# A change to a kernel

A Trainium2 kernel in raw Bass. Each change is traced through the code before it is run; then its result is given, and at the end why.

## The inputs

From the reference program:

~~~python
D_MODEL = 2048
BATCH = 1
SEQ = 256
DEPTH = 1
MEM_LEN = 256
CHUNK = 64
EPS = 1e-6
GLA_HEADS = 4
GLA_DK = D_MODEL // 16
GLA_DV = D_MODEL // 8
GLA_QK = GLA_HEADS * GLA_DK
GLA_V = GLA_HEADS * GLA_DV
GLA_RANK = 16
GLA_TAU = 16.0
GDN_HEADS = 8
GDN_DK = D_MODEL // 16
GDN_DV = D_MODEL // 16
GDN_QK = GDN_HEADS * GDN_DK
GDN_V = GDN_HEADS * GDN_DV
CONV_W = 4
XA_HEADS = 4
XA_DH = D_MODEL // 8
XA_W = XA_HEADS * XA_DH
N_BRANCH = 3
D_FF = ((8 * D_MODEL // 3 + 255) // 256) * 256
IN_SIZES = (GLA_QK, GLA_QK, GLA_V, GLA_RANK, GLA_V,
            2 * GDN_QK + GDN_V, GDN_HEADS, GDN_HEADS, GDN_V,
            XA_W, N_BRANCH * D_MODEL)
W_IN_COLS = sum(IN_SIZES)
kernel_name = "hybrid_gla_gdn_memxattn_macaron"
_drawn_inputs = setup_inputs
def setup_inputs(seed: int = 0) -> dict:
    key = jax.random.key(seed)
    ks = iter(list(jax.random.split(key, 40)))
    L = DEPTH
    def dense(shape, fan_in):
        return jax.random.normal(next(ks), shape, jnp.float32) * (fan_in ** -0.5)
    def gain(n):
        return 1.0 + 0.02 * jax.random.normal(next(ks), (L, n), jnp.float32)
    x = jax.random.normal(next(ks), (BATCH, SEQ, D_MODEL), jnp.float32)
    mem = jax.random.normal(next(ks), (BATCH, MEM_LEN, D_MODEL), jnp.float32)
    dt = jnp.exp(jax.random.uniform(next(ks), (L, GDN_HEADS), jnp.float32,
                                    jnp.log(1e-3), jnp.log(1e-1)))
    gdn_dt_bias = dt + jnp.log(-jnp.expm1(-dt))
    gdn_a_log = jnp.log(jax.random.uniform(next(ks), (L, GDN_HEADS), jnp.float32, 1.0, 16.0))
    return {
        "x": x,
        "mem": mem,
        "n_ffn1_pre": gain(D_MODEL),
        "w_ffn1_gu": dense((L, D_MODEL, 2 * D_FF), D_MODEL),
        "w_ffn1_down": dense((L, D_FF, D_MODEL), D_FF),
        "n_ffn1_post": gain(D_MODEL),
        "n_mix_pre": gain(D_MODEL),
        "w_in": dense((L, D_MODEL, W_IN_COLS), D_MODEL),
        "gla_w_lr2": dense((L, GLA_RANK, GLA_QK), GLA_RANK),
        "gla_b_lr": 0.1 * jax.random.normal(next(ks), (L, GLA_QK), jnp.float32),
        "gla_norm": gain(GLA_DV),
        "gdn_conv": dense((L, CONV_W, 2 * GDN_QK + GDN_V), CONV_W),
        "gdn_a_log": gdn_a_log,
        "gdn_dt_bias": gdn_dt_bias,
        "gdn_norm": gain(GDN_DV),
        "mem_norm": gain(D_MODEL),
        "w_mem_kv": dense((L, D_MODEL, 2 * XA_W), D_MODEL),
        "w_up_gla": dense((L, GLA_V, D_MODEL), GLA_V),
        "w_up_gdn": dense((L, GDN_V, D_MODEL), GDN_V),
        "w_up_xa": dense((L, XA_W, D_MODEL), XA_W),
        "w_out": dense((L, D_MODEL, D_MODEL), D_MODEL),
        "n_mix_post": gain(D_MODEL),
        "n_ffn2_pre": gain(D_MODEL),
        "w_ffn2_gu": dense((L, D_MODEL, 2 * D_FF), D_MODEL),
        "w_ffn2_down": dense((L, D_FF, D_MODEL), D_FF),
        "n_ffn2_post": gain(D_MODEL),
    }
def setup_inputs(seed=0):
    import zlib
    import numpy as np
    out = dict(_drawn_inputs(seed))
    spreads = {}
    factors = {'n_ffn1_pre': 2.868,
     'n_ffn1_post': 4.085,
     'gla_norm': 132.684,
     'gdn_norm': 132.445,
     'mem_norm': 29.717,
     'n_mix_post': 3.944,
     'n_ffn2_pre': 18.825,
     'n_ffn2_post': 93.76,
     'gla_b_lr': 2.807}
    for name, (base, spread) in spreads.items():
        noise = np.random.default_rng([zlib.crc32(name.encode()), seed]).standard_normal(out[name].shape)
        drawn = base * np.exp(spread * noise) if base else spread * noise
        out[name] = __import__('jax').numpy.asarray(drawn.astype(out[name].dtype))
    for name, factor in factors.items():
        out[name] = (out[name] * factor).astype(out[name].dtype)
    return out
~~~

## The kernel

This version passes the check below. Parts that the changes do not touch are left out, as marked.

~~~python
import math
import concourse.bass as bass
from concourse import mybir
from contextlib import ExitStack
D = 2048
SEQ = 256
P = 128
NT = SEQ // P
D_FF = ((8 * D // 3 + 255) // 256) * 256
CW = 512
UK = 2
RING = 4
LOOK = RING
EPS = 1e-6
GLA_H, GLA_DK, GLA_DV = 4, D // 16, D // 8
GLA_TAU = 16.0
GDN_H, GDN_D = 8, D // 16
XA_H, XA_D = 4, D // 8
GLA_QK, GLA_V, RANK = GLA_H * GLA_DK, GLA_H * GLA_DV, 16
GDN_W = GDN_H * GDN_D
XA_W = XA_H * XA_D
TAPS = 4
NEG = -1e30
IN_GQ = 0
IN_GK = IN_GQ + GLA_QK
IN_GV = IN_GK + GLA_QK
IN_LR = IN_GV + GLA_V
IN_GR = IN_LR + RANK
IN_DQ = IN_GR + GLA_V
IN_DK = IN_DQ + GDN_W
IN_DV = IN_DK + GDN_W
IN_B = IN_DV + GDN_W
IN_A = IN_B + GDN_H
IN_DZ = IN_A + GDN_H
IN_XQ = IN_DZ + GDN_W
IN_GATE = IN_XQ + XA_W
KT_D = D // P
KT_F = D_FF // P
KT_O = GLA_V // P
U_D, U_F, U_O = KT_D // UK, KT_F // UK, KT_O // UK
N_GU = D_FF // CW
NG = 4
PHASES = [("gu1", N_GU * 2 * U_D), ("down1", 4 * U_F), ("mem", 4 * U_D), ("proj", NG * 4 * U_D),
          ("gates0", 6 * U_D), ("up0", 6 * U_O), ("gates1", 6 * U_D), ("up1", 6 * U_O),
          ("out", 4 * U_D), ("gu2", N_GU * 2 * U_D), ("down2", 4 * U_F)]
CHUNKS = {"gu1": 2 * N_GU, "down1": 4, "mem": 4, "proj": 4 * NG, "gates0": 6, "up0": 6, "gates1": 6,
          "up1": 6, "out": 4, "gu2": 2 * N_GU, "down2": 4}
UB, QB = {}, {}
# ... lines 49 to 53 left out
N_UNITS = _u
STEP_AT = ([0, 1, None, 2, 3, 4, 5, None] + list(range(6, 26)) + [None, 26, None] + 32 * [None])
TAKE_AT = [U_D - 1, 2 * U_D - 1, STEP_AT.index(22) + 2, 4 * U_D - 1, 5 * U_D - 1, 6 * U_D - 1]
T_X, T_ACT1, T_MEM, T_U, T_M, T_H2, T_ACT2 = 0, 4, 15, 19, 23, 27, 31
R_X, R_MEM, R_D1, R_H1, R_OUT, R_H2, R_D2 = range(7)
LOADED = 48
NORMS = [(R_X, None), (R_MEM, None), (R_D1, None), (R_H1, None), (R_OUT, 0), (R_OUT, 1), (R_H2, None), (R_D2, 0), (R_D2, 1)]
SKEW = RING
SPLIT_SMALL = 20
ONCE = {"act_once": ("wsm_hi", "small_T_ready", "small_out", "tanh_b", "lrT_ready", "softplus", "exp_g", "exp_rest"),
        "pe_once": ("small_done", "small_rows", "lrT_done", "gsum_done"),
        "dve_once": ("wsm_lo", "beta", "a_bias", "softplus_sum", "logdecay", "g_out", "g_rest", "neg_beta")}
LOG_SCALE = -0.5 * math.log(GDN_D)
def hybrid_layer(nc, a, out, h_dram, mk_dram, mv_dram):
# ... lines 68 to 70 left out
    ALU = mybir.AluOpType
    ACT = mybir.ActivationFunctionType
    AXX = mybir.AxisListType.X
    ds = bass.ds
    with ExitStack() as ctx:
        def sb(name, shape, dt=fp32):
            return ctx.enter_context(nc.sbuf_tensor(name, shape, dt))
        def overlay(*groups):
            made = {}
            most, size = 0, {fp32: 4, f32r: 4}
            for group in groups:
                total = 0
                with ExitStack() as c:
                    for name, shape, dt in group:
                        made[name] = c.enter_context(nc.sbuf_tensor(name, shape, dt))
# ... lines 86 to 93 left out
        def sem(name):
            if name not in sems:
                sems[name] = ctx.enter_context(nc.semaphore(name))
            return sems[name]
        def once(name):
            for of, names in ONCE.items():
                if name in names:
                    return sem(of), names.index(name) + 1
# ... lines 102 to 136 left out
        ov = overlay(
            [("nat", [P, NT, D], fp32), ("res", [P, 2, NT, CW], fp32)],
            [("pr", [P, 4, NT, CW], fp32), ("yr", [P, 10, SEQ], fp32)],
            [("gates", [P, 6, NT, CW], fp32)])
        nat, res, pr, yr, gates = (ov[k] for k in ("nat", "res", "pr", "yr", "gates"))
        conv = yr[:, 0:6, :]
        rn = yr[:, 6:10, :].rearrange("p a b -> p (a b)")
# ... lines 144 to 152 left out
        def halves(v, l, h):
            return v.rearrange("p u (b h m) -> p u b h m", h=2, m=1 << l)[:, :, :, h, :]
# ... lines 155 to 159 left out
        masks = sb("masks", [P, 8, P])
        ident = masks[:, 0, :]
        ones = sb("ones", [P, P])
        tri = sb("tri", [P, P])
# ... lines 164 to 192 left out
        acc = ctx.enter_context(nc.psum_tensor("acc", [P, 2, NT, CW], fp32))
        mix = ctx.enter_context(nc.psum_tensor("mix", [P, 4, CW], fp32))
        def m4(b):
            return mix[:, b, :].rearrange("p (u n) -> p u n", n=P)
        def m2(b):
            return mix[:, b, :].rearrange("p (u n) -> p u n", n=SEQ)
        def units(w):
            return w.rearrange("(u k p) n -> u p k n", k=UK, p=P)
        w_gu = [units(a["w_ffn1_gu"][0]), units(a["w_ffn2_gu"][0])]
        w_dn = [units(a["w_ffn1_down"][0]), units(a["w_ffn2_down"][0])]
        w_in, w_kv, w_o = units(a["w_in"][0]), units(a["w_mem_kv"][0]), units(a["w_out"][0])
        w_up = [units(a[k][0]) for k in ("w_up_gla", "w_up_gdn", "w_up_xa")]
        tok = lambda v: v.rearrange("(t p) n -> p t n", p=P)
        x_v, mem_v, out_v = tok(a["x"][0]), tok(a["mem"][0]), tok(out[0])
        h_v = tok(h_dram)
        mk_v = mk_dram.rearrange("(k p) m -> p k m", p=P)
        mv_v = tok(mv_dram)
        hi_ready, lo_ready, unit_used = sem("hi_ready"), sem("lo_ready"), sem("unit_used")
        raw_full = [sem(f"raw_full{s}") for s in range(RING)]
        acc_out = [sem("acc_out0"), sem("acc_out1")]
        t_done, t_hi, t_lo = sem("t_done"), sem("t_hi"), sem("t_lo")
        def half_tiles(count):
            return 2 * count
        def at(base, i, per, j):
            return base + i * per + j
        def norm_at(k, t=None):
            return NORMS.index((k, t)) + 1
        def groups_done(eng, count):
            for name in ("gdn_lo", "gla_lo", "xa_lo"):
                eng.wait_ge(sem(name), count + 1)
        block = ctx.enter_context(nc.Block())
        @block.sync
        def _(sp):
            def load(n, j, pieces):
                s = j % RING
                if not isinstance(n, int) or n >= RING:
                    sp.wait_ge(lo_ready, n - RING + 1)
                col, left = 0, LOADED
                for src in pieces:
                    w = src.shape[-1]
                    inc = left if src is pieces[-1] else 16
                    left -= inc
                    sp.dma_start(raw[:, s, :, col:col + w], src).then_inc(raw_full[s], inc)
                    col += w
            def load_gu(f):
                def step(i):
                    for j in range(2 * U_D):
                        load(at(UB[f"gu{f + 1}"], i, 2 * U_D, j), j,
                             [w_gu[f][j % U_D][:, :, ds(i * CW + j // U_D * D_FF, CW)]])
                step(0)
                with sp.Fori(1, N_GU) as i:
                    step(i)
            def load_down(f):
                with sp.Fori(0, 2) as i:
                    for j in range(2 * U_F):
                        load(at(UB[f"down{f + 1}"], i, 2 * U_F, j), j,
                             [w_dn[f][j % U_F][:, :, ds(i * (2 * CW) + j // U_F * CW, CW)]])
            def load_gates(p):
                with sp.Fori(0, 2) as i:
                    for j in range(3 * U_D):
                        load(at(UB[f"gates{p}"], i, 3 * U_D, j), j,
                             [w_in[j % U_D][:, :, ds(i * CW + (IN_GATE + j // U_D * D + 2 * p * CW), CW)]])
            def load_up(p):
                with sp.Fori(0, 2) as i:
                    for j in range(3 * U_O):
                        load(at(UB[f"up{p}"], i, 3 * U_O, j), j,
                             [w_up[j // U_O][j % U_O][:, :, ds(i * CW + 2 * p * CW, CW)]])
            sp.dma_start(vec[0:KT_D, :], a["n_ffn1_pre"].rearrange("o (k p) -> (o k) p", p=P)).then_inc(sem("gain_in"), 16)
            load_gu(0)
            load_down(0)
            with sp.Fori(0, 2) as i:
                for j in range(2 * U_D):
                    load(at(UB["mem"], i, 2 * U_D, j), j, [w_kv[j % U_D][:, :, ds(i * CW + j // U_D * XA_W, CW)]])
            with sp.Fori(0, NG) as g:
                for j in range(4 * U_D):
                    cols = [[(IN_DQ, 256), (IN_DK, 256)], [(IN_DV, 256), (IN_DZ, 256)],
                            [(IN_GQ, 128), (IN_GK, 128), (IN_GV, 256)], [(IN_GR, 256), (IN_XQ, 256)]][j // U_D]
                    load(at(UB["proj"], g, 4 * U_D, j), j,
                         [w_in[j % U_D][:, :, ds(g * w + o, w)] for o, w in cols])
            load_gates(0)
            load_up(0)
            load_gates(1)
            load_up(1)
            with sp.Fori(0, 4) as i:
                for j in range(U_D):
                    load(at(UB["out"], i, U_D, j), j, [w_o[j][:, :, ds(i * CW, CW)]])
            load_gu(1)
            load_down(1)
            for t in range(NT):
                for c in range(4):
                    if t == 0:
                        sp.wait_ge(sem("h_first"), 4 + c + 1)
                    else:
                        sp.wait_ge(sem("h_ready"), 8 + c + 1)
                    sp.dma_start(out_v[:, t, c * CW:(c + 1) * CW], nat[:, t, c * CW:(c + 1) * CW]).then_inc(sem("out_stored"), 16)
            sp.wait_ge(sem("out_stored"), 8 * 16)
        @block.gpsimd
        def _(pl):
            made = [0]
            def const(ins):
                ins.then_inc(sem("consts"), 1)
                made[0] += 1
                pl.wait_ge(sem("consts"), made[0])
            def select(t, op, fill, base, pattern, mult):
                const(pl.affine_select(out=t, in_=t, compare_op=op, fill=fill, base=base,
                                       pattern=pattern, channel_multiplier=mult))
            const(pl.memset(ident, 0.0))
            select(ident, ALU.not_equal, 1.0, 0, [[-1, P]], 1)
            const(pl.memset(halfn[:, :], -0.5))
            const(pl.memset(cst[:, 0:1], EPS))
# ... lines 303 to 332 left out
            for dst, src in ((gnorm[:, :], a["gla_norm"].broadcast_to([P, GLA_DV])),
# ... lines 334 to 336 left out
                pl.dma_start(dst, src).then_inc(sem("small_in"), 16)
            def rsqrt(k, half=False, t=None):
                n = norm_at(k, t)
                ts = slice(0, NT) if t is None else slice(t, t + 1)
                pl.wait_ge(sem("norm_sum"), n)
                f = 4.0 if half else 1.0
                pl.tensor_scalar(rsw[:, k, ts], ssum[:, k, ts], f / D, f * EPS, ALU.mult, ALU.add).then_inc(sem("norm_mean"), 1)
                pl.wait_ge(sem("norm_mean"), n)
                pl.tensor_tensor(rs[:, k, ts], rsw[:, k, ts], halfn[:, ts], ALU.pow).then_inc(sem("norm_rs"), 1)
            def store_h(b, c):
                pl.wait_ge(sem("h_ready"), 4 * b + c + 1)
                pl.dma_start(h_v[:, :, c * CW:(c + 1) * CW], nat[:, :, c * CW:(c + 1) * CW]).then_inc(sem("h_stored"), 16)
            def fetch(c):
                if c == 0:
                    pl.wait_ge(unit_used, UB["mem"])
                if c >= 2:
                    pl.wait_ge(sem("h_ready"), c - 1)
                pl.dma_start(res[:, c % 2], x_v[:, :, c * CW:(c + 1) * CW]).then_inc(sem(f"res_in{c % 2}"), 16)
                pl.dma_start(post_a[:, c % 2], a["n_ffn1_post"][:, c * CW:(c + 1) * CW].broadcast_to([P, CW])).then_inc(sem(f"res_in{c % 2}"), 16)
            def fetch_block(b, post):
                pl.dma_start(block_post[b][:, :], post.broadcast_to([P, D])).then_inc(sem("post_in"), 16)
                pl.wait_ge(sem("h_stored"), 4 * b * 16)
                pl.dma_start(block_res[b][:, :, :], h_v).then_inc(sem("h_in"), 16)
# ... lines 360 to 387 left out
            with pl.Fori(0, NG) as g:
                groups_done(pl, g)
                pl.dma_start(mkh[:, :, :], mk_v[:, ds(g * 2, 2), :]).then_inc(sem("mkv_in"), 16)
                pl.dma_start(mvh[:, :, :], mv_v[:, :, ds(g * 256, 256)]).then_inc(sem("mkv_in"), 16)
                pl.dma_start(lr2g[:, :], a["gla_w_lr2"][0][:, ds(g * P, P)]).then_inc(sem("mkv_in"), 16)
                pl.memset(att[:, :, :, :], 0.0).then_inc(sem("att_zero"), 1)
                pl.wait_ge(sem("group_consts"), g * 3 + 3)
# ... lines 395 to 423 left out
        def _(pe):
# ... lines 425 to 437 left out
            def chunk(n0, j0, count, hi, lo, par, before, between=None, skip=0, skew=0):
                for j in range(skip, count - skew):
                    unit(n0 + j, j0 + j, hi, lo, UK * j, par, j == 0, j == count - 1, before)
                    if between is not None:
                        between(j0 + j)
# ... lines 443 to 479 left out
            def transposed(tq, src, pair, free=0):
                if not isinstance(tq, int) or tq - free > 0:
                    pe.wait_ge(t_lo, half_tiles(tq - free))
                v = mix[:, 2 * pair:2 * pair + 2, :].rearrange("p b (k s) -> p (b k) s", s=SEQ)
                for blk in range(4):
                    for t in range(NT):
                        ins = nc.tensor.transpose(v[:, blk, t * P:(t + 1) * P], src[:, t, blk * P:(blk + 1) * P], ident)
                ins.then_inc(t_done, 1)
            def gu(f, i, first):
                base, q = UB[f"gu{f + 1}"], QB[f"gu{f + 1}"] // 2
                def between(j):
                    if j == 2 and not first:
                        pe.wait_ge(acc_out[1], q + i)
                        transposed((T_ACT1, T_ACT2)[f] - 1 + i, nat[:, :, CW:2 * CW], 0)
                    if first and j < U_D - 1:
                        pe.wait_ge(t_lo, half_tiles((T_X, T_H2)[f]) + j + 2)
                    if first and f == 0 and j == U_D:
                        pe.wait_ge(sem("vecs_in"), 5 * 16)
                        nc.tensor.transpose(mix[:, 3, 0:4 * KT_D + 4], vec[:, :], ident[0:4 * KT_D + 4, 0:4 * KT_D + 4])
                        nc.tensor.transpose(mix[:, 3, P:P + TAPS * 24], convn[:, :],
                                            ident[0:TAPS * 24, 0:TAPS * 24]).then_inc(sem("vecT_done"), 1)
                if first:
                    front(f, q)
                    pe.wait_ge(t_lo, half_tiles((T_X, T_H2)[f]) + SKEW + 1)
                for half in range(2):
                    chunk(at(base, i, 2 * U_D, half * U_D), half * U_D, U_D, x_hi, x_lo, half, q + i, between,
                          skip=SKEW if first and half == 0 else 0)
            def first_rows(f, c):
                if f == 0:
                    pe.wait_ge(sem(f"x_in{c}"), 16)
                else:
                    pe.wait_ge(sem("h_first"), c + 1)
                v = mix[:, 2 * c:2 * c + 2, :].rearrange("p b (k s) -> p (b k) s", s=SEQ)
                for blk in range(4):
                    ins = nc.tensor.transpose(v[:, blk, 0:P], nat[:, 0, c * CW + blk * P:c * CW + (blk + 1) * P], ident)
                ins.then_inc(sem("first_done"), 1)
            def second_rows(f, c):
                if f == 0:
                    pe.wait_ge(sem(f"x_in{4 + c}"), 16)
                else:
                    pe.wait_ge(sem("h_ready"), 4 + c + 1)
                v = mix[:, 2 * c:2 * c + 2, :].rearrange("p b (k s) -> p (b k) s", s=SEQ)
                for blk in range(4):
                    ins = nc.tensor.transpose(v[:, blk, P:2 * P], nat[:, 1, c * CW + blk * P:c * CW + (blk + 1) * P], ident)
                ins.then_inc(t_done, 1)
            def norm_chunk(f, c):
                if f == 0:
                    pe.wait_ge(sem(f"x_in{c}"), 16)
                else:
                    pe.wait_ge(sem("h_ready"), 4 + c + 1)
                transposed((T_X, T_H2)[f] + c, nat[:, :, c * CW:(c + 1) * CW], c % 2, min(c, 1))
            def down(f):
                base, q = UB[f"down{f + 1}"], QB[f"down{f + 1}"] // 2
                def between(j):
                    if j == 2 and i == 0:
                        pe.wait_ge(acc_out[1], q)
                        transposed((T_ACT1, T_ACT2)[f] + N_GU - 1, nat[:, :, CW:2 * CW], 0)
                    if f == 0 and i == 0 and j in (3, 8, 13, 18):
                        c = (j - 3) // 5
                        pe.wait_ge(sem(f"mem_in{c % 2}"), 16 * (c // 2 + 1))
                        transposed(T_MEM + c, res[:, c % 2], c % 2)
                    if i == 0 and j == U_F - 3:
                        pe.wait_ge(t_lo, half_tiles((T_ACT1, T_ACT2)[f] + N_GU))
# ... lines 543 to 593 left out
            def mixer_steps(slot, g):
# ... lines 595 to 640 left out
                if j == 6:
                    need("vb_ready")
                    for h in range(2):
                        for t in range(NT):
# ... lines 645 to 647 left out
                            nc.tensor.matmul(m4(0)[:, u, :], kt, qt, start=True, stop=True)
                            ins = nc.tensor.transpose(m4(1)[:, u, :], kt, ident)
                    ins.then_inc(sem("kk_done"), 1)
                    need("prob_ready")
                    for mt in range(2):
                        for t in range(NT):
                            ins = nc.tensor.transpose(m2(3)[:, mt, t * P:(t + 1) * P], prob[:, t, mt * P:(mt + 1) * P], ident)
                    ins.then_inc(sem("xa_pT"), 1)
                if j == 7:
                    need("l_ready")
                    for u in range(4):
                        ins = nc.tensor.transpose(m4(0)[:, u, :], lmat[:, u, :], ident)
                    ins.then_inc(sem("ux_done"), 1)
                    need("probT_ready")
# ... lines 662 to 666 left out
                for l in range(1, 7):
                    if j == 6 + 2 * l:
                        need("xt_ready", g * 6 + l)
                        need("lleft_ready", g * 6 + l)
                        for h in range(2):
                            two = slice(2 * h, 2 * h + 2)
                            nc.tensor.matmul(m4(0)[:, h, :], lleft[l - 1][:, h * P:(h + 1) * P], halves(xinv[:, two, :], l, 1),
                                             start=True, stop=True)
                            ins = nc.tensor.transpose(m4(2)[:, h, :], xleft[:, h, :], ident)
                        ins.then_inc(sem("ux_done"), 1)
                    if j == 7 + 2 * l:
# ... lines 678 to 684 left out
                if j == 9:
                    need("xa_lo", g + 2)
                    pe.wait_ge(acc_out[0], qp + g * 2 + 2)
                    for b in range(2):
                        for t in range(NT):
                            ins = nc.tensor.transpose(m2(3)[:, b, t * P:(t + 1) * P], pr[:, 2, t, b * P:(b + 1) * P], ident)
                    ins.then_inc(sem("gla_in"), 1)
                if j == 10:
                    need("gqk_ready")
                    nc.tensor.matmul(mix[:, 3, 0:SEQ], lr2g[:, :], lrT[:, :], start=True, stop=True).then_inc(sem("gla_lr"), 1)
                for n in range(4):
                    if j == 13 + 2 * n:
# ... lines 697 to 699 left out
                        for li in range(2):
                            for t in range(NT):
                                cols = slice(t * P, (t + 1) * P)
                                k_, q_ = (ge[:, li, cols], gq[:, li, cols]) if n or li else (gqk[:, 1, cols], gqk[:, 0, cols])
                                ins = nc.tensor.matmul(m4(3)[:, 2 * li + t, :], k_, q_, start=True, stop=True)
# ... lines 705 to 720 left out
                if j == 22:
# ... lines 722 to 724 left out
                    nc.tensor.matmul(m2(3)[:, 0, :], att[:, 0, 0, :], v[:, 0], start=True, stop=True)
                    nc.tensor.matmul(m2(3)[:, 1, :], att[:, 0, 1, :], v[:, 1], start=True, stop=False)
                    nc.tensor.matmul(m2(3)[:, 1, :], attx, v[:, 0], start=False, stop=True).then_inc(sem("gla_o"), 1)
                if j == 22:
                    need("wT_ready")
                    need("state_ready")
                    for h in range(2):
                        nc.tensor.matmul(m4(0)[:, h, :], xinv[:, 2 * h + 1, :], vb[:, 2 * h + 1, :], start=True, stop=False)
                        ins = nc.tensor.matmul(m4(0)[:, h, :], wTn[:, h, :], state[:, h, :], start=False, stop=True)
                    ins.then_inc(sem("gdn_v1"), 1)
                if j == 23:
                    need("vn_ready", g * 2 + 2)
                    for h in range(2):
                        nc.tensor.matmul(m4(2)[:, 2 * h, :], attnT[:, 2 * h, :], vnew[:, 2 * h, :], start=True, stop=True)
                        nc.tensor.matmul(m4(2)[:, 2 * h + 1, :], attnT[:, 2 * h + 1, :], vnew[:, 2 * h + 1, :], start=True, stop=False)
                        ins = nc.tensor.matmul(m4(2)[:, 2 * h + 1, :], qe[:, h, :], state[:, h, :], start=False, stop=True)
                    ins.then_inc(sem("gdn_o"), 1)
                if j == 26:
                    need("ggo_ready")
                    for b in range(2):
                        for t in range(NT):
                            ins = nc.tensor.transpose(m2(3)[:, b, t * P:(t + 1) * P], ggo[:, t, b * P:(b + 1) * P], ident)
                    ins.then_inc(sem("gla_oT"), 1)
                if j == 26:
                    need("og_ready")
                    for h in range(2):
                        for t in range(NT):
                            ins = nc.tensor.transpose(m2(0)[:, h, t * P:(t + 1) * P], og[:, 2 * h + t, :], ident)
                    ins.then_inc(sem("gdn_oT"), 1)
            def group(g, mixed):
                for c in range(4):
                    chunk(at(UB["proj"], g, 4 * U_D, c * U_D), c * U_D, U_D, u_hi, u_lo, c % 2,
                          QB["proj"] // 2 + g * 2 + c // 2, (lambda j: mixer_steps(j, mixed)) if mixed is not None else small_steps)
            def gate_logits(p, mixed):
                for k in range(6):
                    chunk(at(UB[f"gates{p}"], 0, 0, k * U_D), k * U_D, U_D, u_hi, u_lo, k % 2, QB[f"gates{p}"] // 2 + k // 2,
                          (lambda j: mixer_steps(j, mixed)) if mixed is not None else
                          (lambda j: mixture(2 * p - 1) if j == 1 else None))
            def mixture(n):
                pe.wait_ge(sem("m_ready"), n + 1)
                transposed(T_M + n, msum[:, :, :], 0)
            def up(p):
                groups_done(pe, NG)
                for n2 in range(2):
                    for br in range(3):
                        k = 3 * n2 + br
                        chunk(UB[f"up{p}"] + k * U_O, k * U_O, U_O, o_hi[:, br], o_lo[:, br], k % 2,
                              QB[f"up{p}"] // 2 + k // 2, lambda j: mixture(2 * p) if j == 13 else None)
            def output():
                def between(j):
                    if j == 1:
                        mixture(3)
                    if j == 5:
                        pe.wait_ge(t_lo, half_tiles(T_M + 4))
                pe.wait_ge(t_lo, half_tiles(T_M + 3))
                for c in range(4):
                    chunk(UB["out"] + c * U_D, c * U_D, U_D, x_hi, x_lo, c % 2, QB["out"] // 2 + c // 2, between,
                          skew=SKEW if c == 3 else 0)
                back(UB["out"] + 3 * U_D, 3 * U_D, U_D, x_hi, x_lo, 1, lambda j: first_rows(1, j - 2) if j >= 2 else None)
            pe.wait_ge(sem("first_consts"), 1)
            pe.wait_ge(sem("gain_in"), 16)
            nc.tensor.transpose(mix[:, 3, 0:KT_D], vec[0:KT_D, :], ident[0:KT_D, 0:KT_D]).then_inc(sem("vecT_done"), 1)
            first_rows(0, 0)
            pe.wait_ge(sem("vecT_ready"), 1)
            first_rows(0, 1)
            gu(0, 0, True)
            with pe.Fori(1, N_GU) as i:
                gu(0, i, False)
            down(0)
            memory()
            pe.wait_ge(t_lo, half_tiles(T_U + 4))
            pe.wait_ge(sem("all_consts"), 1)
            group(0, None)
            with pe.Fori(1, NG) as g:
                group(g, g - 1)
            gate_logits(0, NG - 1)
            up(0)
            gate_logits(1, None)
            up(1)
            output()
            gu(1, 0, True)
            with pe.Fori(1, N_GU) as i:
                gu(1, i, False)
            down(1)
        @block.scalar
        def _(ac):
            act = nc.scalar.activation
            def split(n, per_i, j):
                s = j % RING
                i, n0, per = per_i
                load_count = (n0 + LOOK) // RING + j // RING
                ac.wait_ge(raw_full[s], i * (per // RING * LOADED) + LOADED * (load_count + 1))
                ac.wait_ge(unit_used, n + 1)
                act(whi[:, s], raw[:, s], ACT.Copy).then_inc(hi_ready, 1)
            def slots(n0, i, per, tasks, until=None):
                for j in range(per):
                    if until is None or j + LOOK < until:
                        split(at(n0, i, per, j), (i, n0, per), j)
                    tasks(j)
            def squares(k, c, src):
                for t in range(NT):
                    n = 8 * k + 2 * c + t
                    if n:
                        ac.wait_ge(sem("squared"), n)
                    act(junk[:, :], src[:, t, :], ACT.Square, accum_out=ssp[:, k, t, c:c + 1]).then_inc(sem("squared"), 1)
            def square_rows(n, b, t):
                k = (None, R_OUT, R_D2)[b]
                if t == 0:
                    ac.wait_ge(sem("first_half"), b)
                else:
                    ac.wait_ge(unit_used, n + 1)
                ac.wait_ge(sem("squared"), 8 * k + 6 + t)
                act(junk[:, :], acc[:, 1, t, :], ACT.Square, accum_out=ssp[:, k, t, 3:4]).then_inc(sem("squared"), 1)
            def square_product(n, par, b, c):
                k = (None, R_OUT, R_D2)[b]
                ac.wait_ge(unit_used, n + 1)
                for t in range(NT):
                    ac.wait_ge(sem("squared"), 8 * k + 2 * c + t)
                    if t == 1:
                        ac.wait_ge(sem("taken"), 8 * (b - 1) + 2 * c + 1)
                    act(junk[:, :], acc[:, par, t, :], ACT.Square, accum_out=ssp[:, k, t, c:c + 1]).then_inc(sem("squared"), 1)
            def upper_rows(f, c, t):
                v = mix[:, 2 * c:2 * c + 2, :].rearrange("p b (k s) -> p (b k) s", s=SEQ)
                rows, gain = slice(t * P, (t + 1) * P), (0, 3 * KT_D)[f] + 4 * c
                if t == 0:
                    ac.wait_ge(sem("first_done"), 2 * f + c + 1)
                else:
                    ac.wait_ge(t_done, (T_X, T_H2)[f] + c + 1)
                for half in range(2):
                    for blk in (2 * half, 2 * half + 1):
                        ins = act(x_hi[:, 4 * c + blk, rows], v[:, blk, rows], ACT.Copy, scale=vecT[:, gain + blk:gain + blk + 1])
                    ins.then_inc(sem("first_hi") if t == 0 else t_hi, 1)
            def upper(tq, dst, pair, gain=None, scale=1.0):
                v = mix[:, 2 * pair:2 * pair + 2, :].rearrange("p b (k s) -> p (b k) s", s=SEQ)
                ac.wait_ge(t_done, tq + 1)
                if gain is None:
                    act(dst, v, ACT.Copy, scale=scale).then_inc(t_hi, 2)
                else:
                    for half in range(2):
                        for blk in (2 * half, 2 * half + 1):
                            ins = act(dst[:, blk, :], v[:, blk, :], ACT.Copy, scale=vecT[:, gain + blk:gain + blk + 1])
                        ins.then_inc(t_hi, 1)
            def take_out(n, par, dst, k):
                ac.wait_ge(unit_used, n + 1)
                for t in range(NT):
                    ins = act(dst[:, t, :], acc[:, par, t, :], ACT.Copy, scale=rs[:, k, t:t + 1])
                ins.then_inc(acc_out[par], 1)
            def gu(f, i, first):
                n0, q = UB[f"gu{f + 1}"], QB[f"gu{f + 1}"] // 2
                def tasks(j):
                    if first and j in (1, 3):
                        first_upper(f, 2 + j // 2)
                    if first and 3 <= j < 7:
                        c = j - 3
                        squares((R_X, R_H2)[f], c, nat[:, :, c * CW:(c + 1) * CW])
                    if first and f == 0 and j == U_D:
                        ac.wait_ge(sem("vecT_done"), 2)
                        act(vecT[:, KT_D:], mix[:, 3, KT_D:4 * KT_D + 4], ACT.Copy).then_inc(sem("vecT_ready"), 1)
                        act(convT[:, :, :, :].rearrange("p a b c -> p (a b c)"), mix[:, 3, P:P + TAPS * 24],
                            ACT.Copy).then_inc(sem("vecT_ready"), 1)
                        ac.wait_ge(sem("vecT_ready"), 3)
                    if j == 2 and not first:
                        upper((T_ACT1, T_ACT2)[f] - 1 + i, act_hi[:, ds(i * 4 - 4, 4), :], 0)
                    if j == U_D - 1:
                        if first:
                            ac.wait_ge(sem("norm_rs"), norm_at((R_X, R_H2)[f]))
                            ac.wait_ge(t_lo, half_tiles((T_X, T_H2)[f] + 4))
                            if f == 1:
                                ac.wait_ge(sem("h_stored"), 8 * 16)
                        ac.wait_ge(unit_used, at(n0, i, 2 * U_D, j) + 1)
                        if not first:
                            ac.wait_ge(acc_out[1], q + i)
                        for t in range(NT):
                            ins = act(nat[:, t, 0:CW], acc[:, 0, t, :], ACT.Silu, scale=rs[:, (R_X, R_H2)[f], t:t + 1])
                        ins.then_inc(acc_out[0], 1)
                slots(n0, i, 2 * U_D, tasks)
            def first_upper(f, c):
                upper((T_X, T_H2)[f] + c, x_hi[:, 4 * c:4 * c + 4, :], c % 2, (0, 3 * KT_D)[f] + 4 * c)
            def down(f):
                n0, q = UB[f"down{f + 1}"], QB[f"down{f + 1}"] // 2
                def tasks(j):
# ... lines 906 to 912 left out
                    if j % U_F == U_F - 1:
                        par = j // U_F
                        c = 2 * i + par
                        if f == 0:
                            ac.wait_ge(acc_out[par], q + i + 1)
                            squares(R_D1, c, nat[:, :, c * CW:(c + 1) * CW])
                        elif c < 3:
                            square_product(at(n0, i, 2 * U_F, j), par, 2, c)
# ... lines 921 to 925 left out
            def memory():
                def tasks(j):
# ... lines 928 to 931 left out
                    if j in (4, 6, 8, 10):
                        c = (j - 4) // 2
                        squares(R_H1, c, nat[:, :, c * CW:(c + 1) * CW])
                    if j == SPLIT_SMALL:
                        ac.wait_ge(sem("small_in"), 4 * 16)
# ... lines 937 to 954 left out
            def st_step(ins):
                ins.then_inc(sem("st_act"), 1)
                stc[0] += 1
                ac.wait_ge(sem("st_act"), stc[0])
# ... lines 959 to 983 left out
            def mixer_steps(slot, g):
# ... lines 985 to 1036 left out
                if j == 7:
                    need("xa_o")
                    act(o_hi[:, 2, ds(g * 2, 2), :], m2(3), ACT.Copy).then_inc(sem("xa_hi"), 1)
                if j == 9:
                    need("gla_in")
# ... lines 1042 to 1090 left out
                if j == 26:
                    need("gla_oT")
                    act(o_hi[:, 0, ds(g * 2, 2), :], m2(3), ACT.Copy).then_inc(sem("gla_hi"), 1)
                if j == 26:
                    need("gdn_oT")
                    act(o_hi[:, 1, ds(g * 2, 2), :], m2(0), ACT.Copy).then_inc(sem("gdn_hi"), 1)
            def free_chunk(c, mixed):
                if c < 4:
                    for name in (("gdn_in",), ("gdn_in", "silu_zr"), ("gla_in", "gla_o"), ("xa_in", "silu_zr"))[c]:
                        ac.wait_ge(sem(name), mixed + 1)
                else:
                    groups_done(ac, mixed + 1)
# ... lines 1103 to 1113 left out
                        elif mixed is not None:
                            free_chunk(c, mixed)
                        take_out(at(UB["proj"], g, 4 * U_D, (c + 1) * U_D - 1), c % 2, pr[:, c], R_H1)
                slots(UB["proj"], g, 4 * U_D, tasks)
            def gate_logits(p, mixed):
                def tasks(j):
                    if mixed is not None:
                        mixer_steps(j, mixed)
                    elif j == 1:
                        mixture(2 * p - 1)
                    if j in TAKE_AT:
                        k = TAKE_AT.index(j)
                        if mixed is not None:
                            free_chunk(k, mixed)
                        elif k == 0:
                            ac.wait_ge(sem("m_ready"), 2 * p)
                        take_out(UB[f"gates{p}"] + (k + 1) * U_D - 1, k % 2, gates[:, k], R_H1)
                slots(UB[f"gates{p}"], 0, 6 * U_D, tasks)
            def mixture(n):
                upper(T_M + n, x_hi[:, 4 * n:4 * n + 4, :], 0, scale=0.5)
            def up(p):
                def tasks(j):
                    if j % U_O == 0:
                        k = j // U_O
                        if k == 0:
                            ac.wait_ge(acc_out[1], QB[f"gates{p}"] // 2 + 3)
                        act(gates[:, k], gates[:, k], ACT.Tanh, scale=0.5).then_inc(sem("gate_ready"), 1)
                    if j == 13:
                        mixture(2 * p)
                slots(UB[f"up{p}"], 0, 6 * U_O, tasks)
            def output():
                def tasks(j):
                    if j == 1:
                        mixture(3)
                    if j % U_D == U_D - 1 and j < 3 * U_D:
                        c = j // U_D
                        square_product(UB["out"] + j, c % 2, 1, c)
                    if j == 4 * U_D - SKEW - 1:
                        square_rows(None, 1, 0)
                    if j == 4 * U_D - 3:
                        upper_rows(1, 0, 0)
                        square_rows(UB["out"] + 4 * U_D - 1, 1, 1)
                    if j == 4 * U_D - 2:
                        upper_rows(1, 1, 0)
                slots(UB["out"], 0, 4 * U_D, tasks)
            for t in range(NT):
                for c in range(2):
                    ac.dma_start(nat[:, t, c * CW:(c + 1) * CW], x_v[:, t, c * CW:(c + 1) * CW]).then_inc(sem(f"x_in{4 * t + c}"), 16)
            for c in (2, 3):
                ac.dma_start(nat[:, :, c * CW:(c + 1) * CW], x_v[:, :, c * CW:(c + 1) * CW]).then_inc(sem(f"x_in{c}"), 16)
            ac.wait_ge(sem("first_consts"), 1)
            act(bias_c[:, :], cst[:, 0:1], ACT.Copy)
            ac.wait_ge(sem("vecT_done"), 1)
            act(vecT[:, 0:KT_D], mix[:, 3, 0:KT_D], ACT.Copy).then_inc(sem("vecT_ready"), 1)
            ac.wait_ge(sem("vecT_ready"), 1)
            for s in range(RING):
                if s % 2 == 0:
                    upper_rows(0, s // 2, 0)
                ac.wait_ge(raw_full[s], LOADED)
                act(whi[:, s], raw[:, s], ACT.Copy).then_inc(hi_ready, 1)
            upper_rows(0, 0, 1)
            upper_rows(0, 1, 1)
            gu(0, 0, True)
            with ac.Fori(1, N_GU) as i:
                gu(0, i, False)
            down(0)
            memory()
            group(0, None)
            with ac.Fori(1, NG) as g:
                group(g, g - 1)
            gate_logits(0, NG - 1)
            up(0)
            gate_logits(1, None)
            up(1)
            output()
            upper_rows(1, 0, 1)
            upper_rows(1, 1, 1)
            gu(1, 0, True)
            with ac.Fori(1, N_GU) as i:
                gu(1, i, False)
            down(1)
        @block.vector
        def _(ve):
            tt, stt, ts = nc.vector.tensor_tensor, nc.vector.scalar_tensor_tensor, nc.vector.tensor_scalar
            def split(n, j):
                s = j % RING
                ve.wait_ge(hi_ready, n + LOOK + 1)
                tt(wlo[:, s], raw[:, s], whi[:, s].bitcast(fp32), ALU.subtract).then_inc(lo_ready, 1)
            def slots(n0, i, per, tasks, until=None):
                for j in range(per):
                    tasks(j)
                    if until is None or j + LOOK < until:
                        split(at(n0, i, per, j), j)
            def lower(tq, dst, dst_hi, pair, gain=None, scale=None):
                v = mix[:, 2 * pair:2 * pair + 2, :].rearrange("p b (k s) -> p (b k) s", s=SEQ)
# ... lines 1209 to 1223 left out
            def first_lower(f, c):
                rows = slice(4 * c, 4 * c + 4)
                lower((T_X, T_H2)[f] + c, x_lo[:, rows, :], x_hi[:, rows, :], c % 2, (0, 3 * KT_D)[f] + 4 * c)
            def lower_rows(f, c, t):
                v = mix[:, 2 * c:2 * c + 2, :].rearrange("p b (k s) -> p (b k) s", s=SEQ)
                rows, gain = slice(t * P, (t + 1) * P), (0, 3 * KT_D)[f] + 4 * c
                for half in range(2):
                    if t == 0:
                        ve.wait_ge(sem("first_hi"), 4 * f + 2 * c + half + 1)
                    else:
                        ve.wait_ge(t_hi, half_tiles((T_X, T_H2)[f] + c) + half + 1)
                    for blk in (2 * half, 2 * half + 1):
                        ins = stt(x_lo[:, 4 * c + blk, rows], v[:, blk, rows], vecT[:, gain + blk:gain + blk + 1],
                                  x_hi[:, 4 * c + blk, rows].bitcast(fp32), ALU.mult, ALU.subtract)
                    ins.then_inc(sem("first_lo") if t == 0 else t_lo, 1)
            def norm_sum(k, t=None):
                ts = slice(0, NT) if t is None else slice(t, t + 1)
                ve.wait_ge(sem("squared"), 8 * k + 8 - (t == 0))
                nc.vector.tensor_reduce(ssum[:, k, ts], ssp[:, k, ts], AXX, ALU.add).then_inc(sem("norm_sum"), 1)
            def residual_rows(b, t, c):
                k, cs = (None, R_OUT, R_D2)[b], slice(c * CW, (c + 1) * CW)
                if c == 0:
                    ve.wait_ge(sem("norm_rs"), norm_at(k, t))
                    ve.wait_ge(sem("h_in"), 16 * b)
                    ve.wait_ge(sem("taken"), 8 * b - 1 + t)
                ins = stt(nat[:, t, cs], nat[:, t, cs], rs[:, k, t:t + 1], block_res[b][:, t, cs], ALU.mult, ALU.add)
                ins.then_inc(sem("h_first" if t == 0 else "h_ready"), 1)
            def residual(b, k, c):
                if c == 0:
                    ve.wait_ge(sem("norm_rs"), norm_at(k))
                cs = slice(c * CW, (c + 1) * CW)
                ve.wait_ge(sem(f"res_in{c % 2}"), 32 * (c // 2 + 1))
                for t in range(NT):
                    ins = stt(nat[:, t, cs], nat[:, t, cs], rs[:, k, t:t + 1], post_a[:, c % 2], ALU.mult, ALU.mult)
                ins.then_inc(sem("normed"), 1)
                ve.wait_ge(sem("normed"), c + 1)
                tt(nat[:, :, cs], nat[:, :, cs], res[:, c % 2], ALU.add).then_inc(sem("h_ready"), 1)
            def gu(f, i, first):
                n0, q = UB[f"gu{f + 1}"], QB[f"gu{f + 1}"] // 2
                k = (R_X, R_H2)[f]
                def tasks(j):
                    if first and j == 1:
                        first_lower(f, 2)
                    if first and j == 4:
                        first_lower(f, 3)
                    if first and j == 6:
                        norm_sum(k)
                    if j == 2 and not first:
                        rows = ds(i * 4 - 4, 4)
                        lower((T_ACT1, T_ACT2)[f] - 1 + i, act_lo[:, rows, :], act_hi[:, rows, :], 0)
                    if j == 2 * U_D - 1:
                        if first:
                            ve.wait_ge(sem("norm_rs"), norm_at(k))
                        ve.wait_ge(unit_used, at(n0, i, 2 * U_D, j) + 1)
                        ve.wait_ge(acc_out[0], q + i + 1)
                        ve.wait_ge(t_done, (T_ACT1, T_ACT2)[f] + i)
                        for t in range(NT):
                            ins = stt(nat[:, t, CW:2 * CW], acc[:, 1, t, :], rs[:, k, t:t + 1], nat[:, t, 0:CW], ALU.mult, ALU.mult)
                        ins.then_inc(acc_out[1], 1)
                slots(n0, i, 2 * U_D, tasks)
            def take_rows(n, b, t):
                k, cs = (None, R_OUT, R_D2)[b], slice(3 * CW, 4 * CW)
                if t == 0:
                    ve.wait_ge(sem("first_half"), b)
                else:
                    ve.wait_ge(unit_used, n + 1)
                ve.wait_ge(sem("squared"), 8 * k + 6 + t + 1)
                tt(nat[:, t, cs], acc[:, 1, t, :], block_post[b][:, cs], ALU.mult).then_inc(sem("taken"), 1)
                if t == 1:
                    ve.wait_ge(sem("taken"), 8 * b)
                    nc.vector.engine_nop().then_inc(acc_out[1], 1)
            def take_product(n, par, b, c):
                ve.wait_ge(unit_used, n + 1)
                cs = slice(c * CW, (c + 1) * CW)
                if b == 0:
                    nc.vector.tensor_copy(nat[:, :, cs], acc[:, par]).then_inc(acc_out[par], 1)
                    return
                if c == 0:
                    ve.wait_ge(sem("post_in"), 16 * b)
                tt(nat[:, 1, cs], acc[:, par, 1, :], block_post[b][:, cs], ALU.mult).then_inc(sem("taken"), 1)
                ve.wait_ge(sem("squared"), 8 * (None, R_OUT, R_D2)[b] + 2 * c + 1)
                tt(nat[:, 0, cs], acc[:, par, 0, :], block_post[b][:, cs], ALU.mult).then_inc(sem("taken"), 1)
                ve.wait_ge(sem("taken"), 8 * (b - 1) + 2 * c + 2)
                ve.wait_ge(sem("squared"), 8 * (None, R_OUT, R_D2)[b] + 2 * c + 2)
# ... lines 1308 to 1362 left out
            def mixer_steps(slot, g):
# ... lines 1364 to 1367 left out
                def conv_taps(b):
                    need("conv_seed", g * 3 + b + 1)
                    for s in range(1, TAPS):
                        if s > 1:
                            need("conv_tap", g * 6 + 2 * b + s - 1)
                        for h in range(2):
                            y = conv[:, 2 * b + h, s:SEQ]
                            ins = stt(y, mix[:, b, h * SEQ:(h + 1) * SEQ - s], cwg[:, 3 * (TAPS - 1 - s) + b, h:h + 1], y,
                                      ALU.mult, ALU.add)
                        ins.then_inc(sem("conv_tap" if s < TAPS - 1 else "conv_done"), 1)
                if j == 0:
                    groups_done(ve, g)
                    nc.vector.tensor_copy(gs[:, :, :], st[:, :, :, ds(g * 2, 2)].rearrange("p a t h -> p (a t) h")).then_inc(sem("group_consts"), 1)
                    nc.vector.tensor_copy(cwg[:, :, :], convT[:, :, :, ds(g * 2, 2)].rearrange("p a b h -> p (a b) h")).then_inc(sem("group_consts"), 1)
                    nc.vector.tensor_copy(blr[:, :], vecT[:, ds(g + 4 * KT_D, 1)]).then_inc(sem("group_consts"), 1)
                    conv_taps(0)
                if j == 1:
# ... lines 1385 to 1433 left out
                def left(l):
                    need("x_ready", g * 7 + l)
                    nc.vector.tensor_copy(xleft.rearrange("p h (t b m) -> p (h t) b m", t=NT, m=1 << l),
                                          halves(xinv, l, 0)).then_inc(sem("xt_ready"), 1)
                for l in range(7):
                    if l == 0 and j == 7:
                        need("ux_done", g * 7 + 1)
                        tt(zb[:, :, :], m4(0), lev[:, 0, :].unsqueeze(1).broadcast_to([P, 4, P]), ALU.mult).then_inc(sem("z_ready"), 1)
                        need("z_ready", g * 7 + 1)
                        tt(xinv, ident.unsqueeze(1).broadcast_to([P, 4, P]), zb[:, :, :], ALU.subtract).then_inc(sem("x_ready"), 1)
                        left(1)
                    if l and j == 6 + 2 * l:
# ... lines 1446 to 1455 left out
                if j == 8:
                    need("xa_hi")
                    tt(o_lo[:, 2, ds(g * 2, 2), :], m2(3), o_hi[:, 2, ds(g * 2, 2), :].bitcast(fp32), ALU.subtract).then_inc(sem("xa_lo"), 1)
                if j == 10:
                    need("lsl", g * 2 + 1)
# ... lines 1461 to 1520 left out
                if j == 26:
                    need("gla_hi")
                    tt(o_lo[:, 0, ds(g * 2, 2), :], m2(3), o_hi[:, 0, ds(g * 2, 2), :].bitcast(fp32), ALU.subtract).then_inc(sem("gla_lo"), 1)
                if j == 26:
                    need("gdn_hi")
                    tt(o_lo[:, 1, ds(g * 2, 2), :], m2(0), o_hi[:, 1, ds(g * 2, 2), :].bitcast(fp32), ALU.subtract).then_inc(sem("gdn_lo"), 1)
            def group(g, mixed):
                slots(UB["proj"], g, 4 * U_D, small_steps if mixed is None else (lambda j: mixer_steps(j, mixed)))
            def gate_logits(p, mixed):
                slots(UB[f"gates{p}"], 0, 6 * U_D, (lambda j: mixer_steps(j, mixed)) if mixed is not None else
                      (lambda j: mixture(2 * p - 1) if j == 1 else None))
            def mixture(n):
                rows = slice(4 * n, 4 * n + 4)
                lower(T_M + n, x_lo[:, rows, :], x_hi[:, rows, :], 0, scale=0.5)
            def up(p):
                def tasks(j):
                    if j % U_O == U_O - 1:
# ... lines 1538 to 1541 left out
                        if br == 0:
                            ve.wait_ge(t_done, T_M + n)
                            stt(msum[:, :, :], gates[:, k], 1.0, acc[:, k % 2], ALU.add, ALU.mult).then_inc(acc_out[k % 2], 1)
                        else:
                            stt(mtmp[:, :, :], gates[:, k], 1.0, acc[:, k % 2], ALU.add, ALU.mult).then_inc(acc_out[k % 2], 1)
                            ve.wait_ge(acc_out[k % 2], QB[f"up{p}"] // 2 + k // 2 + 1)
                            ve.wait_ge(acc_out[(k - 1) % 2], QB[f"up{p}"] // 2 + (k - 1) // 2 + 1)
# ... lines 1549 to 1610 left out
_INS = ["x", "mem", "n_ffn1_pre", "w_ffn1_gu", "w_ffn1_down", "n_ffn1_post", "n_mix_pre", "w_in", "gla_w_lr2",
# ... lines 1612 to 1614 left out
def kernel(**inputs):
# ... lines 1616 to 1622 left out
    for name in _INS:
        arr = _np.ascontiguousarray(inputs[name])
        arrays[name] = arr
        aps[name] = nc.dram_tensor(name, arr.shape, _mybir.dt.from_np(arr.dtype), kind="ExternalInput").ap()
    out = nc.dram_tensor("out", (1, SEQ, D), f32, kind="ExternalOutput").ap()
    h = nc.dram_tensor("h_scratch", (SEQ, D), f32, kind="Internal").ap()
    mk = nc.dram_tensor("mk_scratch", (XA_W, SEQ), f32, kind="Internal").ap()
    mv = nc.dram_tensor("mv_scratch", (SEQ, XA_W), f32, kind="Internal").ap()
# ... lines 1631 to 1634 left out
~~~

## The check

Each version is built for the chip and then run in the instruction-level simulator with its race detector on. The run must end, and the outputs must be finite and agree with the reference within bounds. A version can fail by a data race, a semaphore race, a deadlock, NaN or inf, wrong values, a read of memory that it has not written, or a refusal by the build. The simulator fills memory that was never written with NaN and refuses most reads of bytes that still belong to an earlier tile.

## Change 1, to the kernel above

~~~diff
--- before.py
+++ after.py
@@ -235,11 +235,18 @@
                     sp.dma_start(raw[:, s, :, col:col + w], src).then_inc(raw_full[s], inc)
                     col += w
             def load_gu(f):
-                def step(i):
+                def step(i, early=False):
                     for j in range(2 * U_D):
                         load(at(UB[f"gu{f + 1}"], i, 2 * U_D, j), j,
                              [w_gu[f][j % U_D][:, :, ds(i * CW + j // U_D * D_FF, CW)]])
-                step(0)
+                        if early and j in (1, 3):
+                            for c in range(2):
+                                if j == 1:
+                                    sp.dma_start(nat[:, 1, c * CW:(c + 1) * CW], x_v[:, 1, c * CW:(c + 1) * CW]).then_inc(sem(f"x_in{4 + c}"), 16)
+                                else:
+                                    cs = slice((2 + c) * CW, (3 + c) * CW)
+                                    sp.dma_start(nat[:, :, cs], x_v[:, :, cs]).then_inc(sem(f"x_in{2 + c}"), 16)
+                step(0, f == 0)
                 with sp.Fori(1, N_GU) as i:
                     step(i)
             def load_down(f):
@@ -787,6 +794,8 @@
             first_rows(0, 0)
             pe.wait_ge(sem("vecT_ready"), 1)
             first_rows(0, 1)
+            for _ in range(10):
+                nc.tensor.transpose(acc[:, 1, 0, 0:P], ident, ident)
             gu(0, 0, True)
             with pe.Fori(1, N_GU) as i:
                 gu(0, i, False)
@@ -1156,11 +1165,8 @@
                     if j == 4 * U_D - 2:
                         upper_rows(1, 1, 0)
                 slots(UB["out"], 0, 4 * U_D, tasks)
-            for t in range(NT):
-                for c in range(2):
-                    ac.dma_start(nat[:, t, c * CW:(c + 1) * CW], x_v[:, t, c * CW:(c + 1) * CW]).then_inc(sem(f"x_in{4 * t + c}"), 16)
-            for c in (2, 3):
-                ac.dma_start(nat[:, :, c * CW:(c + 1) * CW], x_v[:, :, c * CW:(c + 1) * CW]).then_inc(sem(f"x_in{c}"), 16)
+            for c in range(2):
+                ac.dma_start(nat[:, 0, c * CW:(c + 1) * CW], x_v[:, 0, c * CW:(c + 1) * CW]).then_inc(sem(f"x_in{c}"), 16)
             ac.wait_ge(sem("first_consts"), 1)
             act(bias_c[:, :], cst[:, 0:1], ACT.Copy)
             ac.wait_ge(sem("vecT_done"), 1)
~~~

### Trace

1. The diff, in order.
- `load_gu`: `step` gets `early`. After loads j=1 and j=3 of the first gu1 step, SP issues four DMAs into `nat`. At j=1 these are `nat[:, 1, 0:512]` and `nat[:, 1, 512:1024]` on `x_in4` and `x_in5`. At j=3 these are `nat[:, :, 1024:1536]` and `nat[:, :, 1536:2048]` on `x_in2` and `x_in3`.
- PE: ten `transpose(acc[:, 1, 0, 0:P], ident, ident)` between `first_rows(0, 1)` and `gu(0, 0, True)`. They touch one PSUM bank and no semaphore.
- ACT: the six start DMAs become two, `nat[:, 0, 0:512]` and `nat[:, 0, 512:1024]` on `x_in0` and `x_in1`.

2. Coverage of `nat`. The old loops wrote (t=0, c=0,1), (t=1, c=0,1), and both t for c=2,3. The new set is ACT with (t=0, c=0,1), SP at j=1 with (t=1, c=0,1), and SP at j=3 with `cs = slice((2 + c) * CW, (3 + c) * CW)`, which gives 1024:1536 and 1536:2048. The union is the same 2 x 2048 columns, and no piece is written twice. The sources `x_v[:, 1, ...]` and `x_v[:, :, cs]` match their destinations in shape, [128, 512] and [128, 2, 512].

3. Semaphore values. The old code gave `x_in{4 * t + c}` for t=1 as x_in4 and x_in5; the new code gives `x_in{4 + c}`, the same names. `x_in{2 + c}` gives x_in2 and x_in3. Each has exactly one DMA of 16. The waits are `pe.wait_ge(sem(f"x_in{c}"), 16)` and `pe.wait_ge(sem(f"x_in{4 + c}"), 16)`. Sixteen can only be met by the full completion of the one DMA, so no second increment can fill a count. The issuing engine does not matter to this.

4. Is `early` true more than once? `step(0, f == 0)` is true only for f=0. The Fori call is `step(i)`, early False. `load_gu(1)` passes False, so `nat` is not overwritten when it holds h in the second FFN.

5. Could SP block before it issues the x pieces? The order is the gain DMA, load 0, load 1, two x pieces, load 2, load 3, two x pieces, load 4. For n=0..3, `if not isinstance(n, int) or n >= RING` is False, because UB for gu1 is the first phase and i is the Python integer 0. The first SP wait is at n=4, `wait_ge(lo_ready, 1)`, after all four x DMAs are issued. So no x piece sits behind a wait that depends on x. This closes the cycle question for SP.

6. The other side: ACT in its start loop does `upper_rows(0, 0, 0)`, then waits `raw_full[0]` and `raw_full[1]`, then does `upper_rows(0, 1, 0)`, then waits for slots 2 and 3. `upper_rows(0, c, 0)` needs `first_done` from `first_rows(0, c)`, which needs x_in0 or x_in1. Both come from ACT DMAs issued before any ACT wait. `raw_full` comes from SP loads 0..3, which have no wait. No new dependency loops back.

7. Does ACT read `nat` on the strength of having issued the DMAs itself? DMA completion is asynchronous in the old form as well, so each reader needs a chain.
- `squares` runs at j=3..6 with c=0..3. Before `gu`, ACT runs `upper_rows(0, 0, 1)` and `upper_rows(0, 1, 1)`, which wait `t_done` 1 and 2. PE increments these after `second_rows` has waited on x_in4 and x_in5, and after x_in0 and x_in1 in program order.
- `first_upper(f, 2)` at j=1 waits `t_done` 3, and `first_upper(f, 3)` at j=3 waits 4. `norm_chunk` increments these behind `x_in2` and `x_in3`. Squares c=2 is at j=5 and c=3 at j=6, both later. The order of calls inside `front` is left out, but it is unchanged and every printed helper carries its wait.

8. Overwrites of `nat`. ACT's Silu writes `nat[:, t, 0:CW]` at j=U_D-1=7, after `t_lo` of chunk 4 and after its squares; `norm_rs` is also waited on. DVE writes 512:1024 after `acc_out[0]`. All four x DMAs have landed before that through the chain of step 7. The overlay partners `pr`, `yr` and `gates` belong to later phases in the printed lines, and the DMAs still start at the kernel head without any semaphore before them, as data with no earlier printed owner. A use of that region in the left-out start lines cannot be read here.

9. U_D was put at 7+1=8 above: KT_D = 2048/128 = 16 and UK = 2, so U_D = 8. That agrees.

10. PE transposes, operands. `ident` is `masks[:, 0, :]`, fp32 [128, 128], in SBUF. `acc[:, 1, 0, 0:P]` is fp32 [128, 128], 512 bytes at the start of one bank. The in and identity forms match `first_rows`. `ident` is complete behind `pe.wait_ge(sem("first_consts"), 1)`, which the earlier transposes already rely on, and no printed later write touches slot 0.

11. Does anyone share that bank then? acc is [P, 2, 2, 512] with 2 KiB per (par, t), so the target is par 1, t 0. ACT and DVE at this time read `mix` and SBUF. Their first printed access to par 1 is the DVE `stt(... acc[:, 1, t, :] ...)` at j=15, behind `unit_used` for unit 15. That increment comes from PE far behind the ten transposes. The Trainium skill's PSUM page forbids two engines on one bank and quadrant; no second engine is there.

12. Ten writes to the same bytes without a wait: the Trainium skill's TensorE page states that MATMULs start and complete in program order, and a transpose is a MATMUL in transpose mode. All are full-array, with no row tiles, so the different-row-tile hazard does not apply.

13. Do the written bits spoil the later sum? The fp32 transposes leave the bits of columns 0..127 set. Half 1 of the first gu step runs `chunk(..., half=1, ...)` with skip=0, so `unit` gets `j == 0` as its start argument. By the PSUM page, a `first_mm` matmul clears the bank's bits and overwrites, so the identity values vanish. `unit` and `front` are partly left out; the printed half-0 chunk uses `skip=SKEW`, so `front` stands for units 0..3 of par 0, away from this bank. Any start there would also only clear bits with no group open in par 1, t 0.

14. Names and Python: `for _ in range(10)` binds a local inside the PE body, and nothing printed reads it. The SP inner `c` is used immediately. `nat` and `x_v` are defined before the block. No new semaphore name and no new buffer appears.

15. Weighing: the data moves and counts are identical, and SP issues the x pieces ahead of its first wait. The riskiest new access is the unsignalled write to `acc[:, 1, 0, 0:P]`, closed by the `j == 0` start of the half-1 chunk and the `unit_used` wait before the first read. The forecast is that the version passes, with small doubt left for the omitted bodies of `front` and `unit`.

Verdict before the run: it passes the check (chance of passing: 93 in 100).

### Result

The version passed the check. It also gave the right result on a Trainium2 chip.

## Why change 1 passed

A near version deadlocked:

~~~text
DeadlockException: Deadlock detected!
simulate(): machine quiescent with 8 timeline(s) still parked — deadlock:
  Core 0: DVE waits for ACT, ACT waits for SP, SP waits for DVE.
  The program has branches, so an instruction said to be still to come may never run.
  Core 0: DVE is stuck at I-12852 (TensorTensor, kernel.py:1208): hi_ready (Sem100) is 16 and must be >= 17. ACT I-10431 (Activation, kernel.py:828) would add 1, but comes 1 instruction after I-10430, where ACT is stuck; 495 more instructions would add to it.
[cut]
~~~

From that version to this one:

~~~diff
--- before.py
+++ after.py
@@ -236,9 +236,9 @@
                     col += w
             def load_gu(f):
-                def step(i, f=1):
+                def step(i, early=False):
                     for j in range(2 * U_D):
                         load(at(UB[f"gu{f + 1}"], i, 2 * U_D, j), j,
-                             [w_gu[w][j % U_D][:, :, ds(i * CW + j // U_D * D_FF, CW)]])
-                        if f == 0 and j in (1, 3):
+                             [w_gu[f][j % U_D][:, :, ds(i * CW + j // U_D * D_FF, CW)]])
+                        if early and j in (1, 3):
                             for c in range(2):
                                 if j == 1:
@@ -247,6 +247,5 @@
                                     cs = slice((2 + c) * CW, (3 + c) * CW)
                                     sp.dma_start(nat[:, :, cs], x_v[:, :, cs]).then_inc(sem(f"x_in{2 + c}"), 16)
-                w = f
-                step(0, f)
+                step(0, f == 0)
                 with sp.Fori(1, N_GU) as i:
                     step(i)
~~~

The easiest place to break is the second parameter that `step` gains. `step` is also called as `step(i)` in the Fori, and its body picks phase and weights with `f`. Here the parameter is `early=False`, so `f` in `UB[f"gu{f + 1}"]` and `w_gu[f]` stays that of `load_gu` on every trip.

The near version named it `f=1`. `step(0, f)` was right, but `step(i)` in `load_gu(0)` used `UB["gu2"]`. Its weights stayed right through `w`. The UB fill is left out; summing PHASES gives 600, so trip 1, j=0 has n=616 and SP waits for `lo_ready` >= 613.

Only loads 0 to 15 were issued. ACT converted those 16 and, likely, waits on `raw_full[0]` for load 16. DVE, at unit 12, needs `hi_ready` 12+4+1=17: the message's 16 against 17, and its ring DVE, ACT, SP. The deciding rule, from code and message, is that a wait's target must be reachable by increments that do not depend on anything the waiter does after that wait.

The moved x pieces sit after loads 1 and 3, before SP's first wait at n=4. The warm-up transposes write `acc[:, 1, 0, 0:P]`; by the PSUM page a starting matmul clears the bits and overwrites.

The trace in hindsight. The forecast was right. Step 5 held: all four x pieces are issued before SP's first wait, `wait_ge(lo_ready, 1)` at n=4. Steps 7, 11 and 13 closed the readers of `nat` and the transposes. Step 4 noted `step(i)` with early False but did not ask which `f` and which base that call uses on later trips, the point the near version broke. Steps 7 and 13 leaned on the left-out `front` and `unit`, step 5 on the left-out fill of UB, and step 8 on unseen start lines; the passing check and the right result on the chip settle those doubts for this version.

To carry over. When a nested load helper gains a parameter, check that its name hides no outer variable used in semaphore targets, and work out the targets for the call that takes the default as well as the first call.
